# A change to a kernel

A Trainium2 kernel in raw Bass. Each change is traced through the code before it is run; then its result is given, and at the end why.

## The inputs

From the reference program:

~~~python
D_MODEL = 1024
BATCH = 1
SEQ = 512
DEPTH = 1
S5_GROUPS = 16
S5_GROUP_DIM = 16
S5_WIDTH = S5_GROUPS * S5_GROUP_DIM
S5_STATE = 64
S5_DT_MIN = 1e-3
S5_DT_MAX = 1e-1
MLSTM_HEADS = 4
MLSTM_HEAD_DIM = 96
MLSTM_WIDTH = MLSTM_HEADS * MLSTM_HEAD_DIM
MLSTM_CHUNK = 128
CONV_WIDTH = 4
FOX_HEADS = 6
FOX_HEAD_DIM = 64
FOX_WIDTH = FOX_HEADS * FOX_HEAD_DIM
FOX_BLOCK = 128
N_BRANCHES = 3
FFN_HIDDEN = -(-8 * D_MODEL // (3 * 256)) * 256
EPS = 1e-6
IN_SIZES = (S5_WIDTH,
            MLSTM_WIDTH,
            MLSTM_WIDTH,
            MLSTM_WIDTH,
            MLSTM_HEADS,
            MLSTM_HEADS,
            FOX_WIDTH,
            FOX_WIDTH,
            FOX_WIDTH,
            FOX_HEADS,
            N_BRANCHES * D_MODEL)
N_IN = S5_WIDTH + 3 * MLSTM_WIDTH + 2 * MLSTM_HEADS + 3 * FOX_WIDTH + FOX_HEADS + N_BRANCHES * D_MODEL
kernel_name = 'hybrid_s5_mlstm_fox_adaln'
~~~

The reference program's inputs, by name, type and shape:

~~~text
x: float32 [1, 512, 1024]
c: float32 [1, 1024]
mod_w: float32 [1, 1024, 6144]
mod_b: float32 [1, 6144]
norm1_g: float32 [1, 1024]
norm2_g: float32 [1, 1024]
w_in: float32 [1, 1024, 5646]
b_in: float32 [1, 5646]
s5_a_re: float32 [1, 16, 64]
s5_a_im: float32 [1, 16, 64]
s5_log_dt: float32 [1, 16]
s5_b_re: float32 [1, 16, 64, 16]
s5_b_im: float32 [1, 16, 64, 16]
s5_c_re: float32 [1, 16, 16, 64]
s5_c_im: float32 [1, 16, 16, 64]
s5_d: float32 [1, 256]
s5_w_glu: float32 [1, 256, 256]
mlstm_conv_w: float32 [1, 4, 384]
mlstm_conv_b: float32 [1, 384]
mlstm_wq: float32 [1, 4, 96, 96]
mlstm_wk: float32 [1, 4, 96, 96]
mlstm_norm_g: float32 [1, 384]
w_up_s5: float32 [1, 256, 1024]
w_up_mlstm: float32 [1, 384, 1024]
w_up_fox: float32 [1, 384, 1024]
w_out: float32 [1, 1024, 1024]
ffn_w1: float32 [1, 1024, 2816]
ffn_w3: float32 [1, 1024, 2816]
ffn_w2: float32 [1, 2816, 1024]
final_g: float32 [1024]
~~~

## The kernel

This version passes the check below. Parts that the changes do not touch are left out, as marked.

~~~python
import math
from contextlib import ExitStack
import concourse.bass as bass
from concourse import mybir
F32 = mybir.dt.float32
F32R = mybir.dt.float32r
I32 = mybir.dt.int32
ALU = mybir.AluOpType
ACT = mybir.ActivationFunctionType
AX = mybir.AxisListType
P = 128
D = 1024
KB = D // P
L = 512
NT = L // P
# ... lines 16 to 19 left out
NS5 = S5W // GD * NST // P
MH, MD = 4, 96
MW = MH * MD
FH, FD = 6, 64
FW = FH * FD
NEG = -1.0e30
MAGIC = 1.5 * 2.0 ** 23
TWO_PI = 2.0 * math.pi
C1 = 6.28125
C2 = 0.0019352436065673828
C3 = TWO_PI - C1 - C2
TURN = 6.2831850
OFF_MQK = S5W
OFF_MI = S5W + 3 * MW
OFF_MF = OFF_MI + MH
OFF_FQ = OFF_MF + MH
OFF_FF = OFF_FQ + 3 * FW
# ... lines 37 to 45 left out
V_N1, V_N2, V_MOD, V_BIN, V_CW, V_CB, V_NG, V_D = 0, 8, 16, 64, 108, 120, 123, 126
VB = {"u": 0, "mqk": 2, "mv": 5, "mo": 8, "fq": 11, "fk": 14, "fv": 17, "g": 20}
# ... lines 48 to 54 left out
PJ = [0, 512, 896, 1152]
def bcast(ap, n):
    return ap.unsqueeze(2).broadcast_to([ap.shape[0], ap.shape[1], n])
def build(nc, x, c, mod_w, mod_b, norm1_g, norm2_g, w_in, b_in, a_re, a_im, log_dt, b_re, b_im,
# ... lines 59 to 61 left out
    with es:
# ... lines 63 to 66 left out
        def sem(name):
            return es.enter_context(nc.semaphore(name))
# ... lines 69 to 76 left out
        ident = sm("ident", [P])
        negmask = sm("negmask", [P])
        ones = sm("ones", [P])
        vec = sm("vec", [P])
        s5c = sm("s5c", [P])
# ... lines 82 to 84 left out
        cf = sm("cf", [KB])
        sp = sm("sp", [26, NS5])
        bmask = sm("bmask", [2, 32])
        spi = sm("spi", [NS5], I32)
        th_hi_r = sm("th_hi_r", [NS5], F32R)
        fbias = sm("fbias", [1])
        bq8 = sm("bq8", [3])
        ngh = sm("ngh", [3])
        ssq = sm("ssq", [NT])
        rstd = sm("rstd", [NT])
# ... lines 95 to 99 left out
        ldt2 = sm("ldt2", [2])
        hb = sm("hb", [27])
# ... lines 102 to 113 left out
        modA = at("modA", [P, 4, 2 * D], F32, 7)
        raw = at("raw", [P, 4, KB, P], F32, 39)
# ... lines 116 to 133 left out
        xtok = at("xtok", [P, NT, D], F32, 115)
# ... lines 135 to 154 left out
        Z = X + 29.5
        vm = at("vm", [P, NT, MH, MD + 1], F32, Z)
        msq = at("msq", [P, NT, MW], F32, Z)
        mo = at("mo", [P, 3, L], F32, Z + 6.125)
# ... lines 159 to 164 left out
        modB = at("modB", [P, 4, 2 * D], F32, Z)
        fcum = at("fcum", [10, L], F32, Z + 36.125)
        rows1 = at("rows1", [P, P], F32, Z + 36.125)
        rows2 = at("rows2", [P, P], F32, Z + 36.625)
# ... lines 169 to 180 left out
        modrow = at("modrow", [1, 2, 512], F32, Z + 32.125)
# ... lines 182 to 210 left out
        ps = [es.enter_context(nc.psum_tensor(f"bank{i}", [P, 512], F32)) for i in range(8)]
        s_const = sem("constants_ready")
        s_zero = sem("zeroed_for_dma")
        s_rows = sem("rows2_loaded")
        s_rows1 = sem("rows1_loaded")
        s_ldt = sem("log_dt_repeated")
        s_x = [sem(f"x_loaded{i}") for i in range(NT)]
        s_mod0 = [sem(f"mod_first_loaded{i}") for i in range(KB)]
        s_small = sem("small_weights_loaded")
        s_s5w = sem("s5_weights_loaded")
        w_loaded = [sem(f"w_loaded{i}") for i in range(4)]
        w_hi = sem("w_hi_ready")
        w_lo = sem("w_lo_ready")
# ... lines 224 to 229 stand in the diff
        s_modd = sem("mod_first_summed_dve")
        s_mrow = sem("mod_row_done")
        s_mrowc = sem("mod_row_copied")
        s_mod1 = sem("mod_first_columns")
# ... lines 234 to 239 left out
        s_std = sem("std_ready")
        s_xn = sem("x_normalised")
# ... lines 242 to 247 left out
        s_scal = sem("s5_scalar_inputs")
        s_trig = sem("s5_trig")
# ... lines 250 to 282 left out
        s_pad = sem("padding_zeroed")
# ... lines 284 to 328 left out
        s_halfb = sem("scaled_biases_ready")
# ... lines 330 to 341 left out
        def win_cols(kind, i):
            c0 = COL0[kind] + P * i
            return w_in[:, c0:c0 + P].rearrange("(k p) n -> p k n", p=P)
        def row_view(v, r):
            return v.rearrange("(r n) -> r n", n=P) if r > 1 else v.rearrange("(r n) -> r n", r=1)
        ROWS1 = []
        row = 0
        for v, n in ((norm1_g, 8), (norm2_g, 8), (mod_b, 48), (b_in[0:OFF_MI], 11), (b_in[OFF_FQ:OFF_FF], 9),
                     (b_in[OFF_G:NIN], 24), (None, 12), (conv_b, 3), (norm_g, 3), (s5_d, 2)):
            ROWS1.append((conv_w.rearrange("t (i n) -> (t i) n", n=P) if v is None else row_view(v, n), n, row))
# ... lines 352 to 355 left out
        for s in range(S_F1):
            count[s % 4] += 16 * (3 if s == 0 or S_UP <= s < S_OUT else 1)
            SLOT_LOADS[s] = count[s % 4]
        for s in range(S_F1, S_F2 + 24):
# ... lines 360 to 366 stand in the diff
        KM_AT = (9, 12)
        Y5_AT = (14, 17)
        MQK_AT = [18 + 3 * h for h in range(MH)]
        FOX_AT = 31
        LATE = (2, 4, 3, 5)
# ... lines 372 to 375 left out
        BT_BANK = (2, 3, 4, 7)
        VIN_BANK = ((3, 4), (2, 7))
        Y5_BANK = (3, 4)
# ... lines 379 to 399 stand in the diff
            sp_.dma_start(raw[:, 2], win_cols(*A_CHUNKS[2])).then_inc(w_loaded[2], 16)
            for q, src in enumerate((c_re, c_im)):
                for dup in range(2):
                    sp_.dma_start(cdup[:, q, :, dup, :], src.rearrange("(i g) p n -> (g p) i n", g=8)
                                  ).then_inc(s_s5w, 16)
            sp_.wait_ge(s_zero, 2)
            for c0, n, at0 in ((OFF_MF, MH, 0), (OFF_FF, FH, MH), (OFF_MI, MH, 32)):
                sp_.dma_start(fbias[at0:at0 + n, :], b_in[c0:c0 + n].rearrange("(n a) -> n a", a=1)
                              ).then_inc(s_small, 16)
            sp_.dma_start(raw[:, 3], win_cols(*A_CHUNKS[3])).then_inc(w_loaded[3], 16)
            sp_.dma_start(wglu[:], w_glu.rearrange("(k p) n -> p k n", p=P)).then_inc(s_small, 16)
            sp_.wait_ge(s_pad, 2)
            for q, src in enumerate((wq, wk)):
                for e, (h, _, p0, p1, d0) in enumerate(HEAD_PARTS):
                    sp_.dma_start(wqk[p0:p1, 6 * q + e, :], src[h, d0:d0 + p1 - p0, :]).then_inc(s_small, 16)
            for s in range(4, NA):
                sp_.wait_ge(w_mm, s - 3)
                sp_.dma_start(raw[:, s % 4], win_cols(*A_CHUNKS[s])).then_inc(w_loaded[s % 4], 16)
# ... lines 418 to 429 left out
                for q in range(max(0, 3 * (s - SLAB_T)), min(32, 3 * (s - SLAB_T) + 3)):
# ... lines 431 to 434 left out
                    k, c0 = q % KB, LATE[q // KB] * D
                    sp_.dma_start(slab[:, q % 4], mod_w[k * P:(k + 1) * P, c0:c0 + D]).then_inc(s_slab[q % 4], 16)
            for e in range(2 * KB):
                s = S_UP + e
                sp_.wait_ge(w_mm, s - 3)
                if e < KB:
                    for w, k0, k1 in ((w_up_s5, 0, 2), (w_up_m, 2, 5), (w_up_f, 5, 8)):
                        sp_.dma_start(raw[:, s % 4, k0:k1, :],
                                      w[:, e * P:(e + 1) * P].rearrange("(k p) n -> p k n", p=P)
                                      ).then_inc(w_loaded[s % 4], 16)
                else:
                    n = e - KB
                    sp_.dma_start(raw[:, s % 4], w_out[:, n * P:(n + 1) * P].rearrange("(k p) n -> p k n", p=P)
                                  ).then_inc(w_loaded[s % 4], 16)
# ... lines 449 to 451 left out
            sp_.dma_start(gfin[:], final_g.rearrange("(a n) -> a n", a=1).broadcast_to([P, D])).then_inc(s_gf, 16)
            with sp_.Fori(0, NF // 2) as i:
                for u in range(4):
# ... lines 455 to 457 left out
                    sp_.dma_start(raw[:, s % 4],
                                  w[:, bass.ds(i * (2 * P) + (u // 2) * P, P)].rearrange("(k p) n -> p k n", p=P)
                                  ).then_inc(w_loaded[s % 4], 16)
            with sp_.Fori(0, 2) as i:
                for u in range(12):
# ... lines 463 to 466 left out
                    sp_.dma_start(raw[:, s % 4, 0:nk, :],
                                  w2[r0:r0 + nk * P, bass.ds(i * (4 * P) + n * P, P)].rearrange("(k p) n -> p k n", p=P)
                                  ).then_inc(w_loaded[s % 4], 16)
            for t in range(NT):
                sp_.wait_ge(s_oa, t + 1)
                sp_.wait_ge(s_ot, t + 1)
                sp_.dma_start(out[t * P:(t + 1) * P, :], otok[:, t]).then_inc(s_out, 16)
# ... lines 474 to 479 stand in the diff
            pool.wait_ge(s_const, 2)
            nc.gpsimd.affine_select(out=ident[:], in_=ident[:], compare_op=ALU.not_equal, fill=1.0, base=0,
                                    pattern=[[-1, P]], channel_multiplier=1).then_inc(s_const, 1)
            nc.gpsimd.affine_select(out=negmask[:], in_=negmask[:], compare_op=ALU.is_ge, fill=NEG, base=0,
                                    pattern=[[-1, P]], channel_multiplier=1).then_inc(s_const, 1)
            nc.gpsimd.memset(raw[:, 0], 0.0).then_inc(s_pad, 1)
            nc.gpsimd.iota(tpos[:], pattern=[[4, P]], base=0, channel_multiplier=0,
                           allow_small_or_imprecise_dtypes=True).then_inc(s_const, 1)
            nc.gpsimd.memset(wqk[:], 0.0).then_inc(s_pad, 1)
# ... lines 489 to 495 stand in the diff
            for h in range(MH):
                for j in range(NT):
                    pool.wait_ge(s_mp, NT * h + j + 1)
# ... lines 499 to 501 left out
            for e in range(2, 18):
                n = e - 11
                if n >= 1:
                    pool.wait_ge(s_sq, n + 1)
                    if n == 1:
                        T(sqa[:], sq[:, 0], sq[:, 1], ALU.add).then_inc(s_sqa, 1)
                    else:
                        pool.wait_ge(s_sqa, n - 1)
                        T(sqa[:], sqa[:], sq[:, n % 2], ALU.add).then_inc(s_sqa, 1)
            for k in H2_POOL:
                pool.wait_ge(s_hf, k + 1)
                T(h_lo[:, k], htm2[:, k % 4], h_hi[:, k].bitcast(F32), ALU.subtract).then_inc(s_hlop, 1)
            pool.wait_ge(s_alo, NF)
            for n in range(1, KB - 1):
                pool.wait_ge(s_sq, KB + n + 1)
                if n == 1:
                    T(sqa2[:], sq2[:, 0], sq2[:, 1], ALU.add).then_inc(s_sqa, 1)
                else:
                    pool.wait_ge(s_sqa, KB - 3 + n)
                    T(sqa2[:], sqa2[:], sq2[:, n % 2], ALU.add).then_inc(s_sqa, 1)
        @block.scalar
        def _(act):
            steps = [0]
            def link(ins):
                steps[0] += 1
# ... lines 527 to 538 stand in the diff
                act.wait_ge(s_x[t], 16)
                A(xnT[:, 2 * t:2 * t + 2, :].rearrange("p a b -> p (a b)"), xtok[:, t], ACT.Square,
                  accum_out=ssq[:, t:t + 1]).then_inc(s_ssq, 1)
# ... lines 542 to 550 stand in the diff
                link(A(tab_c[:], tab_c[:], ACT.Abs))
                A(tab_c[:], tab_c[:], ACT.Sin, bias=halfpi[:, 0:1], scale=-TURN).then_inc(s_tab, 1)
            def hi(s):
                act.wait_ge(w_loaded[s % 4], SLOT_LOADS[s])
                if s >= 4:
                    act.wait_ge(w_mm, s - 2)
                A(w_high(s), raw[:, s % 4], ACT.Copy).then_inc(w_hi, 1)
            def evac(s):
                kind, i = A_CHUNKS[s]
                src = ps[s % 2]
                act.wait_ge(w_mm, s + 1)
                if kind == "f":
                    act.wait_ge(s_small, 16 * 16)
                    A(fz[:], src[0:36, :], ACT.Identity, bias=fbias[0:36, 0:1]).then_inc(s_evac, 1)
# ... lines 565 to 567 left out
                if kind == "u":
                    A(uj[:, i], src[:].rearrange("p (c j) -> p j c", j=4), ACT.Identity, bias=b).then_inc(s_evac, 1)
                elif kind in ("mqk", "fk"):
                    dst = {"mqk": mqk, "fk": kf}[kind]
                    A(dst[:, i], src[:], ACT.Identity, bias=b).then_inc(s_evac, 1)
                elif kind in ("mv", "fv"):
# ... lines 574 to 576 left out
                    A(vtmp[:, v % 2], src[:], ACT.Identity, bias=b).then_inc(s_evac, 1)
                elif kind == "mo":
                    act.wait_ge(s_halfb, 4)
                    A(mo[:, i], src[:], ACT.Tanh, bias=hb[:, 24 + i:25 + i], scale=0.5).then_inc(s_evac, 1)
                elif kind == "fq":
                    act.wait_ge(s_pad, 4)
                    A(qpad[0:FD, 2 * i, :], src[0:FD, :], ACT.Identity, bias=bq8[0:FD, i:i + 1],
                      scale=FD ** -0.5)
                    A(qpad[FD:P, 2 * i + 1, :], src[FD:P, :], ACT.Identity,
                      bias=bq8[FD:P, i:i + 1], scale=FD ** -0.5).then_inc(s_evac, 1)
                else:
# ... lines 588 to 595 left out
                    A(gates[:, i], src[:], ACT.Tanh, bias=hb[:, i:i + 1], scale=0.5).then_inc(s_evac, 1)
            def v_copy(v):
                act.wait_ge(s_vt, v + 1)
                src = ps[6][:].rearrange("p (t n) -> p t n", n=P)
                if v >= 3:
# ... lines 601 to 607 stand in the diff
                    ins = A(vm[:, :, h, d0:d0 + c1 - c0], src[:, :, c0 - v * P:c1 - v * P], ACT.Copy)
                ins.then_inc(s_vc, 1)
            def fox_copy(n):
                t, h = divmod(n, FH)
# ... lines 612 to 615 left out
            def fox_exp(n):
                t, h = divmod(n, FH)
# ... lines 618 to 622 left out
                ln = P * (t + 1)
                A(pf[:, n % 2, 0:ln], ps[3 + n % 2][:, 0:ln], ACT.Exp, bias=nmx[:, n % 2:n % 2 + 1],
                  accum_out=rsum[:, n:n + 1]).then_inc(s_fe, 1)
            def fox_hi(t):
# ... lines 627 to 640 stand in the diff
                b, g = modc[:, k:k + 1], gs1[:, k:k + 1]
                if k % 2:
                    if k >= 3:
                        act.wait_ge(s_hlo, k - 1)
                    A(hs[:, 1], xnT[:, k], ACT.Identity, bias=b, scale=g).then_inc(s_hs, 1)
# ... lines 646 to 651 stand in the diff
                if 3 <= t < NA + 3:
                    evac(t - 3)
                if 11 <= t < 17:
                    v_copy(t - 11)
                if t == 7:
                    tables()
                if t == B_AT + 3:
# ... lines 659 to 664 left out
                    A(blocks[:, :, 0:3], blocks[:, :, 3:4].broadcast_to([P, 16, 3, 32]), ACT.Copy).then_inc(s_brep, 1)
# ... lines 666 to 681 left out
                if t in (10, 12, 14):
# ... lines 683 to 686 left out
                    A(ctmp[:], cx[:, ci], ACT.Tanh, scale=0.5).then_inc(s_convt, 1)
# ... lines 688 to 692 left out
                for h in range(MH):
                    a = MQK_AT[h]
                    if t == a + 3:
# ... lines 696 to 700 left out
                        A(qr[:, h % 2, :], ps[2][0:MD, :], ACT.Copy, scale=0.5).then_inc(s_mqkc, 1)
                        A(kr[:, h % 2, :], ps[5][0:MD, :], ACT.Copy, scale=0.5 * MD ** -0.5).then_inc(s_mqkc, 1)
# ... lines 703 to 707 left out
                for i in range(2):
                    if t == 33 + 2 * i:
                        act.wait_ge(s_glu, i + 1)
                        act.wait_ge(s_ymm, 2)
                        A(pb[:, i], ps[(2, 7)[i]][:], ACT.Tanh, scale=0.5).then_inc(s_glut, 1)
                if t == 36:
                    act.wait_ge(s_mvar, 1)
                    A(mrms[:], mrms[:], ACT.Sqrt, bias=epst[:, 0:1], scale=1.0 / MD).then_inc(s_mstd, 1)
                if t == 38:
                    act.wait_ge(s_y5, 2)
                    act.wait_ge(s_ms, NT * MH)
                    for i in range(2):
                        A(ys_hi[:, i].rearrange("p (c j) -> p j c", j=4), y5[:, i], ACT.Copy,
                          scale=0.5).then_inc(s_yhi, 1)
                if t == 42:
                    act.wait_ge(s_hm, 3)
                    for i in range(3):
                        A(ym_hi[:, i], hm[:, i], ACT.Identity, scale=ngh[:, i:i + 1]).then_inc(s_yhi, 1)
# ... lines 726 to 762 left out
            for n in range(S_F1 - 3 - S_OUT, KB):
                if n == KB - 1:
                    act.wait_ge(w_mm, S_F1 - 1)
                    for s in range(S_F1, S_F1 + 2):
                        act.wait_ge(w_loaded[s % 4], SLOT_LOADS[s])
                        A(whi4[:, s % 4], raw[:, s % 4], ACT.Copy).then_inc(w_hi, 1)
# ... lines 769 to 773 left out
            A(rstd[:], ps[5][:, 0:NT], ACT.Sqrt, bias=epst[:, 0:1], scale=1.0 / D).then_inc(s_std, 1)
            act.wait_ge(w_loaded[(S_F1 + 2) % 4], SLOT_LOADS[S_F1 + 2])
            A(whi4[:, (S_F1 + 2) % 4], raw[:, (S_F1 + 2) % 4], ACT.Copy).then_inc(w_hi, 1)
# ... lines 777 to 783 left out
            act.wait_ge(w_loaded[s % 4], SLOT_LOADS[s])
            act.wait_ge(w_mm, S_F1)
            A(whi4[:, s % 4], raw[:, s % 4], ACT.Copy).then_inc(w_hi, 1)
# ... lines 787 to 792 left out
            with act.Fori(0, NF // 2 - 1) as i:
                for u in range(2):
                    silu_pair(i, u)
                    for w in range(2):
                        s = S_F1 + 4 + 2 * u + w
                        act.wait_ge(w_loaded[s % 4], SLOT_LOADS[s] + i * 16)
                        act.wait_ge(w_mm, i * 4 + (s - 3))
                        A(whi4[:, s % 4], raw[:, s % 4], ACT.Copy).then_inc(w_hi, 1)
            def hi_w2(q):
                s = S_F2 + q
                nk = W2K[q % 3]
                act.wait_ge(w_loaded[s % 4], SLOT_LOADS[s])
                act.wait_ge(w_mm, s - 3)
                A(whi4[:, s % 4, 0:nk], raw[:, s % 4, 0:nk], ACT.Copy).then_inc(w_hi, 1)
# ... lines 807 to 828 left out
            A(rstd[:], ps[6][:, 8:8 + NT], ACT.Sqrt, bias=epst[:, 0:1], scale=1.0 / D).then_inc(s_std, 1)
            for t in range(NT):
                act.wait_ge(s_std, 4)
                act.wait_ge(s_og, t + 1)
                A(otok[:, t, 0:512], otok[:, t, 0:512], ACT.Copy, scale=rstd[:, t:t + 1]).then_inc(s_oa, 1)
        @block.vector
        def _(dve):
            V = nc.vector
            steps = [0]
            def link(ins):
                steps[0] += 1
                ins.then_inc(dve_step, 1)
                dve.wait_ge(dve_step, steps[0])
            V.memset(rows2[:], 0.0).then_inc(s_zero, 1)
            V.memset(fbias[:], 0.0).then_inc(s_zero, 1)
            V.memset(epst[:], EPS).then_inc(s_zero, 1)
            V.memset(halfpi[:], math.pi / 2).then_inc(s_zero, 1)
# ... lines 846 to 849 left out
            ins.then_inc(s_zero, 1)
            V.memset(warm2[:], 0.0).then_inc(s_act, 2)
            dve.wait_ge(s_rows, 16 * 5)
            V.tensor_copy(rows2[64:72, :].rearrange("i (g n) -> i g n", g=2),
# ... lines 854 to 862 stand in the diff
            def tt(o, a, b, op):
                link(V.tensor_tensor(o, a, b, op))
            def ts(o, a, s1, s2, op0, op1=None):
                link(V.tensor_scalar(o, a, s1, s2, op0, op1) if op1 is not None
# ... lines 867 to 913 stand in the diff
                ts(r, r, MAGIC, None, ALU.subtract)
# ... lines 915 to 928 stand in the diff
                ts(c_(CM1), c_(T1), -2.0, None, ALU.mult)
                tt(c_(T1), c_(MAG), c_(CM1), ALU.mult)
                tt(c_(PP), c_(EM1), c_(T1), ALU.add)
                tt(c_(QQ), c_(MAG), c_(SN), ALU.mult)
                tt(c_(T1), are, are, ALU.mult)
                tt(c_(T2), aim, aim, ALU.mult)
                tt(c_(DEN), c_(T1), c_(T2), ALU.add)
                link(V.reciprocal(c_(DEN), c_(DEN)))
                tt(c_(T1), c_(PP), are, ALU.mult)
                tt(c_(T2), c_(QQ), aim, ALU.mult)
                tt(c_(CR), c_(T1), c_(T2), ALU.add)
                tt(c_(CR), c_(CR), c_(DEN), ALU.mult)
                tt(c_(T1), c_(QQ), are, ALU.mult)
                tt(c_(T2), c_(PP), aim, ALU.mult)
                tt(c_(CI), c_(T1), c_(T2), ALU.subtract)
                tt(c_(CI), c_(CI), c_(DEN), ALU.mult)
                ts(c_(NCI), c_(CI), -1.0, None, ALU.mult)
                ts(c_(NAI), c_(QQ), -1.0, None, ALU.mult)
                ts(c_(AR), c_(PP), 1.0, None, ALU.add)
# ... lines 948 to 955 left out
            def b_block(j):
                if j == 3:
                    dve.wait_ge(s_s5w, 16 * 6)
                    link(times(bbar[:], bsrc[:], CR, CI, NCI, bx, by, GD))
                else:
                    link(times(bbar[:], bbar[:], AR, QQ, NAI, bx, by, GD))
                V.tensor_tensor(bpad[:, :, :, j].rearrange("n q i g p -> n (q i) g p"),
                                bbar[:].rearrange("n q i p -> n (q i) p").unsqueeze(2).broadcast_to([P, 16, 2, GD]),
                                bmask[:, 0].rearrange("n (g p) -> n g p", p=GD).unsqueeze(1).broadcast_to([P, 16, 2, GD]),
                                ALU.mult).then_inc(s_bpad, 1)
            def c_masked():
                dve.wait_ge(s_ct, 1)
                dve.wait_ge(s_bpad, 4)
                for q in range(2):
                    V.tensor_tensor(dall[:, q, :, 0, :], ps[5][:, 256 * q:256 * q + 256].rearrange("n (i p) -> n i p", p=32),
                                    bmask[:, q].unsqueeze(1).broadcast_to([P, NS5, 32]), ALU.mult).then_inc(s_ctc, 1)
# ... lines 972 to 996 stand in the diff
                                   op0=ALU.add, op1=ALU.mult).then_inc(s_modc, 1)
            dve.wait_ge(s_modc, 2)
            dve.wait_ge(s_xnc, KB)
            for k in range(KB):
# ... lines 1001 to 1008 left out
                V.tensor_tensor(h_lo[:, k], hs[:, k % 2], h_hi[:, k].bitcast(F32), ALU.subtract).then_inc(s_hlo, 1)
            lo(2)
            lo(3)
            def s5_rotate(ut):
# ... lines 1013 to 1024 left out
                V.tensor_tensor(pp[:, 1], pp[:, 1], pq[:, 1], ALU.subtract).then_inc(s_rot, 1)
# ... lines 1026 to 1064 left out
            def m_rows():
# ... lines 1066 to 1071 left out
                V.tensor_copy(sel[32:42, :], ident[32:42, 32:42]).then_inc(s_rows_m, 1)
# ... lines 1073 to 1094 left out
            def m_weight(h):
                for j in range(NT):
                    dve.wait_ge(s_ms, NT * h + j + 1)
                    dve.wait_ge(s_me, NT * h + j + 1)
                    b, c0 = m_bank[j]
# ... lines 1100 to 1127 left out
            def nft_row(t):
# ... lines 1129 to 1140 left out
                V.tensor_tensor(nft[32:42, t % 2, 0:ln], v, n_hi.bitcast(F32), ALU.subtract).then_inc(s_nft, 1)
# ... lines 1142 to 1150 left out
            def fox_out(t):
                dve.wait_ge(s_fe, FH * (t + 1))
                link(V.reciprocal(rinv[:, FH * t:FH * t + FH], rsum[:, FH * t:FH * t + FH]))
                dve.wait_ge(s_fv, FH * (t + 1))
# ... lines 1155 to 1158 left out
                V.tensor_tensor(fo[:].rearrange("p (h n) -> p h n", n=FD),
                                ps[6][:, 0:FW].rearrange("p (h n) -> p h n", n=FD),
                                bcast(rinv[:, FH * t:FH * t + FH], FD), ALU.mult).then_inc(s_fo, 1)
# ... lines 1162 to 1165 left out
            def fox_lo(t):
                dve.wait_ge(s_yhi, 5 + t + 1)
                sl = slice(t * P, (t + 1) * P)
                V.tensor_tensor(yf_lo[:, :, sl], fox[:, :, sl], yf_hi[:, :, sl].bitcast(F32),
                                ALU.subtract).then_inc(s_ylo, 1)
            def merge_lo(n):
                dve.wait_ge(s_mhi, n + 1)
                V.scalar_tensor_tensor(out=m_lo[:, n], in0=mt[n % 2][:, 0], scalar=0.5,
                                       in1=m_hi[:, n].bitcast(F32), op0=ALU.mult,
                                       op1=ALU.subtract).then_inc(s_mlo, 1)
# ... lines 1176 to 1204 left out
            def late_columns(g):
# ... lines 1206 to 1210 left out
                if LATE[g] == 4:
                    dve.wait_ge(s_late, g + 1)
                    V.scalar_tensor_tensor(out=gs2[:], in0=modc[:, 32:40], scalar=1.0, in1=vec[:, V_N2:V_N2 + 8],
                                           op0=ALU.add, op1=ALU.mult).then_inc(s_gs2, 1)
            for t in range(1, S_F1):
# ... lines 1216 to 1219 left out
                if t in (39, 42, 45):
                    fox_out((t - 39) // 3)
                if t in (41, 44):
                    fox_out_copy((t - 41) // 3)
# ... lines 1224 to 1234 stand in the diff
                if t == 4:
                    b_block(1)
                    b_block(0)
                if t == C_AT + 2:
# ... lines 1239 to 1290 left out
                if t == 38:
                    for i in range(2):
                        dve.wait_ge(s_yhi, i + 1)
                        V.scalar_tensor_tensor(out=ys_lo[:, i].rearrange("p (c j) -> p j c", j=4), in0=y5[:, i],
                                               scalar=0.5,
                                               in1=ys_hi[:, i].bitcast(F32).rearrange("p (c j) -> p j c", j=4),
                                               op0=ALU.mult, op1=ALU.subtract).then_inc(s_ylo, 1)
# ... lines 1298 to 1302 left out
                if t == 42:
                    for i in range(3):
                        dve.wait_ge(s_yhi, 2 + i + 1)
                        V.scalar_tensor_tensor(out=ym_lo[:, i], in0=hm[:, i], scalar=ngh[:, i:i + 1],
                                               in1=ym_hi[:, i].bitcast(F32), op0=ALU.mult,
                                               op1=ALU.subtract).then_inc(s_ylo, 1)
# ... lines 1309 to 1340 left out
            def lo4(s):
                dve.wait_ge(w_hi, s + 1)
                V.tensor_tensor(wlo[:, s % 4], raw[:, s % 4], whi4[:, s % 4].bitcast(F32),
                                ALU.subtract).then_inc(w_lo, 1)
# ... lines 1345 to 1355 left out
            dve.wait_ge(s_std, 2)
            V.reciprocal(rstd[:], rstd[:]).then_inc(s_rr, 1)
# ... lines 1358 to 1370 left out
            def act_product(n, u, dst):
# ... lines 1372 to 1376 left out
                V.tensor_tensor(dst(a_lo), aa[:, u], dst(a_hi).bitcast(F32), ALU.subtract).then_inc(s_alo, 1)
            with dve.Fori(0, NF // 2 - 1) as i:
                for u in range(2):
                    n = i * 2 + u
                    act_product(n, u, lambda a: a[:, bass.ds(n, 1), :].rearrange("p a b -> p (a b)"))
                    for w in range(2):
                        s = S_F1 + 4 + 2 * u + w
                        dve.wait_ge(w_hi, i * 4 + (s + 1))
                        V.tensor_tensor(wlo[:, s % 4], raw[:, s % 4], whi4[:, s % 4].bitcast(F32),
                                        ALU.subtract).then_inc(w_lo, 1)
            def lo_w2(q):
# ... lines 1388 to 1390 left out
                V.tensor_tensor(wlo[:, s % 4, 0:nk], raw[:, s % 4, 0:nk], whi4[:, s % 4, 0:nk].bitcast(F32),
                                ALU.subtract).then_inc(w_lo, 1)
# ... lines 1393 to 1410 left out
            dve.wait_ge(s_std, 3)
            V.reciprocal(rstd[:], rstd[:]).then_inc(s_std, 1)
            dve.wait_ge(s_std, 4)
            for t in range(NT):
                dve.wait_ge(s_fin, NT + t + 1)
                V.scalar_tensor_tensor(out=otok[:, t, 512:D], in0=ps[FBANK[NT + t]][:], scalar=rstd[:, t:t + 1],
                                       in1=gfin[:, 512:D], op0=ALU.mult, op1=ALU.mult).then_inc(s_ot, 1)
        @block.tensor
        def _(pe):
            mm = nc.tensor.matmul
            tr = nc.tensor.transpose
            def split_mm(dst, w_h, w_l, m_h, m_l, first, last):
                mm(dst, w_h, m_l, start=first, stop=False)
                mm(dst, w_h, m_h, start=False, stop=False)
                return mm(dst, w_l, m_h, start=False, stop=last)
            pe.wait_ge(s_const, 5)
# ... lines 1427 to 1444 stand in the diff
                    pe.wait_ge(s_xnc, k - 3)
                for t in range(NT):
                    ins = tr(ps[k % 4][:, t * P:(t + 1) * P], xtok[:, t, k * P:(k + 1) * P], ident[:])
                ins.then_inc(s_xt, 1)
            def keep_clock(n):
# ... lines 1450 to 1466 stand in the diff
                pe.wait_ge(s_bpad, 4)
                for j in range(4):
                    ins = tr(ps[BT_BANK[g]][:, j * P:(j + 1) * P],
                             bpad[:, q, 4 * ut + j].rearrange("n j g p -> n (j g p)"), ident[:])
# ... lines 1471 to 1481 stand in the diff
                    for ut in range(2):
                        c0 = (2 * q + ut) * P
                        ins = tr(ps[5][:, c0:c0 + P], cdup[:, q, ut].rearrange("p a b -> p (a b)"), ident[:])
                ins.then_inc(s_ct, 1)
            def s5_in(ut):
# ... lines 1487 to 1489 left out
                for i in range(4 * ut, 4 * ut + 4):
                    for q in range(2):
                        ins = mm(ps[VIN_BANK[ut][q]][:, (i % 4) * P:(i % 4 + 1) * P], bT[:, q, i, :], u4[:, i],
# ... lines 1493 to 1542 left out
            def m_scores(h):
# ... lines 1544 to 1555 left out
                for j in range(NT):
                    b, c0 = {0: (3, 0), 1: (4, 0), 3: (4, 384), 2: (7, 0)}[j]
                    mm(ps[b][:, c0:c0 + L - P * j], kr[:, h % 2, j * P:(j + 1) * P], qr[:, h % 2, j * P:L],
                       start=True, stop=True).then_inc(s_ms, 1)
            def m_numerators(h):
                pe.wait_ge(s_mk, NT * (h + 1))
                pe.wait_ge(s_pad, 3)
                if h < MH - 1:
                    pe.wait_ge(s_mqkc, 2 * (h + 2))
                for t in range(NT):
                    for j in range(t + 1):
                        c0 = PJ[j] + P * (t - j)
# ... lines 1568 to 1866 left out
~~~

## The check

Each version is built for the chip and then run in the instruction-level simulator with its race detector on. The run must end, and the outputs must be finite and agree with the reference within bounds. A version can fail by a data race, a semaphore race, a deadlock, NaN or inf, wrong values, a read of memory that it has not written, or a refusal by the build. The simulator fills memory that was never written with NaN and refuses most reads of bytes that still belong to an earlier tile.

## Change 1, to the kernel above

~~~diff
--- before.py
+++ after.py
@@ -224,6 +224,7 @@
         w_mm = sem("w_chunk_multiplied")
         act_step = sem("act_step")
         dve_step = sem("dve_step")
+        pool_step = sem("pool_step")
         t_rows = sem("rows_transposed")
         t_cols = sem("columns_copied")
         s_cf = sem("silu_c_ready")
@@ -360,7 +361,8 @@
             SLOT_LOADS[s] = SLOT_LOADS[s - 4] + 16
         assert S_F1 % 4 == 1 and S_F2 % 4 == 1
         (DT, MAG, EM1, ANG, TH, KQ, SN, SH, CM1, PP, QQ, DEN, CR, CI, T1, T2, THP, TLO, POL,
-         T3, AR, NAI, NCI, M4) = range(24)
+         T3, AR, NAI, NCI, M4, PT) = range(25)
+        DVE_COLS = 1536
         C_AT, B_AT = 4, 5
         ANG_AT = {1: (0,), 2: (1, 2, 3), 5: (4, 5, 6, 7)}
         VIN_AT = (8, 10)
@@ -379,21 +381,19 @@
         FBANK = (0, 1, 2, 3, 7, 4, 5, 0)
         @block.sync
         def _(sp_):
-            sp_.wait_ge(s_zero, 1)
-            sp_.dma_start(rows2[96:104, :], row_view(c[0], 8)).then_inc(s_rows, 16)
-            sp_.dma_start(rows2[0:8, :], a_re.rearrange("(i g) n -> i (g n)", g=2)).then_inc(s_rows, 16)
-            sp_.dma_start(rows2[32:40, :], a_im.rearrange("(i g) n -> i (g n)", g=2)).then_inc(s_rows, 16)
-            sp_.dma_start(ldt2[64:72, :], log_dt.rearrange("(i g) -> i g", g=2)).then_inc(s_rows, 16)
-            sp_.dma_start(rows2[104:112, :].rearrange("i (j n) -> i j n", n=32),
-                          s5_d.rearrange("(i n) -> i n", n=32).unsqueeze(1).broadcast_to([NS5, 4, 32])
-                          ).then_inc(s_rows, 16)
-            for src, n, r in ROWS1[5:]:
-                sp_.dma_start(rows1[r:r + n, :], src).then_inc(s_rows1, 16)
             for t in range(NT):
                 sp_.dma_start(xtok[:, t], x[t * P:(t + 1) * P, :]).then_inc(s_x[t], 16)
             for k in range(KB):
                 sp_.dma_start((modA, modB)[k // 4][:, k % 4], mod_w[k * P:(k + 1) * P, 0:2 * D]
                               ).then_inc(s_mod0[k], 16)
+                if k == 2:
+                    for src, n, r in ROWS1[5:]:
+                        sp_.dma_start(rows1[r:r + n, :], src).then_inc(s_rows1, 16)
+                if k == 5:
+                    sp_.wait_ge(s_pad, 1)
+                    for c0, n, at0 in ((OFF_MF, MH, 0), (OFF_FF, FH, MH), (OFF_MI, MH, 32)):
+                        sp_.dma_start(raw[:, 0, :, at0:at0 + n],
+                                      w_in[:, c0:c0 + n].rearrange("(k p) n -> p k n", p=P)).then_inc(w_loaded[0], 16)
             sp_.dma_start(raw[:, 1], win_cols(*A_CHUNKS[1])).then_inc(w_loaded[1], 16)
             sp_.dma_start(bsrc[:, 0], b_re.rearrange("(i g) n p -> (g n) i p", g=2)).then_inc(s_s5w, 16)
             sp_.dma_start(bsrc[:, 1], b_im.rearrange("(i g) n p -> (g n) i p", g=2)).then_inc(s_s5w, 16)
@@ -474,6 +474,7 @@
             sp_.wait_ge(s_out, 16 * NT)
         @block.gpsimd
         def _(pool):
+            steps = [0]
             nc.gpsimd.memset(ident[:], 0.0).then_inc(s_const, 1)
             nc.gpsimd.memset(negmask[:], 0.0).then_inc(s_const, 1)
             nc.gpsimd.memset(ones[:], 1.0).then_inc(s_const, 1)
@@ -489,7 +490,59 @@
             T = nc.gpsimd.tensor_tensor
             nc.gpsimd.memset(hkr[:], 0.0).then_inc(s_const, 1)
             nc.gpsimd.memset(sst[:, :, :, 0:1], 0.0).then_inc(s_const, 1)
-            pool.wait_ge(s_mod1, 2)
+            def link(ins):
+                steps[0] += 1
+                ins.then_inc(pool_step, 1)
+                pool.wait_ge(pool_step, steps[0])
+            def c_(n):
+                return sp[:, n]
+            are, aim, ldt = s5c[:, 0:8], s5c[:, 32:40], s5c[:, 64:72]
+            def tt(o, a, b, op):
+                link(T(o, a, b, op))
+            def ts(o, a, s1, s2, op0, op1=None):
+                link(nc.gpsimd.tensor_scalar(o, a, s1, s2, op0, op1) if op1 is not None
+                     else nc.gpsimd.tensor_scalar(o, a, s1, None, op0))
+            def stt(o, a, s1, b, op0, op1):
+                link(nc.gpsimd.scalar_tensor_tensor(out=o, in0=a, scalar=s1, in1=b, op0=op0, op1=op1))
+            def exact_exp(o, om1, src):
+                ln2_hi, ln2_lo = 0.693359375, math.log(2.0) - 0.693359375
+                ts(c_(T1), src, -200.0, 200.0, ALU.max, ALU.min)
+                ts(c_(KQ), c_(T1), 1.0 / math.log(2.0), MAGIC, ALU.mult, ALU.add)
+                ts(c_(KQ), c_(KQ), MAGIC, None, ALU.subtract)
+                stt(c_(T1), c_(KQ), -ln2_hi, c_(T1), ALU.mult, ALU.add)
+                stt(c_(T1), c_(KQ), -ln2_lo, c_(T1), ALU.mult, ALU.add)
+                ts(c_(POL), c_(T1), 1.0 / math.factorial(8), None, ALU.mult)
+                for n in range(7, 0, -1):
+                    stt(c_(POL), c_(POL), 1.0 / math.factorial(n), c_(T1), ALU.add, ALU.mult)
+                ts(c_(KQ), c_(KQ), 127.0, 0.0, ALU.add, ALU.max)
+                ts(spi[:], c_(KQ), 255.0, float(2 ** 23), ALU.min, ALU.mult)
+                two_k = spi[:].bitcast(F32)
+                stt(o, c_(POL), 1.0, two_k, ALU.add, ALU.mult)
+                if om1 is not None:
+                    tt(om1, c_(POL), two_k, ALU.mult)
+                    stt(om1, two_k, -1.0, om1, ALU.add, ALU.add)
+            pool.wait_ge(t_cols, 1)
+            exact_exp(c_(DT), None, ldt)
+            tt(c_(T3), c_(DT), are, ALU.mult)
+            exact_exp(c_(MAG), c_(EM1), c_(T3))
+            tt(c_(ANG), c_(DT), aim, ALU.mult)
+            ts(c_(KQ), c_(ANG), 1.0 / TWO_PI, MAGIC, ALU.mult, ALU.add)
+            ts(c_(KQ), c_(KQ), MAGIC, None, ALU.subtract)
+            for part in (C1, C2, C3):
+                stt(c_(ANG), c_(KQ), -part, c_(ANG), ALU.mult, ALU.add)
+            nc.gpsimd.tensor_scalar(c_(TH), c_(ANG), -3.1415925, 3.1415925, ALU.max, ALU.min).then_inc(s_scal, 1)
+            pool.wait_ge(s_scal, 1)
+            ts(c_(THP), c_(TH), 1.0 / TWO_PI, None, ALU.mult)
+            link(nc.gpsimd.tensor_copy(th_hi_r[:], c_(THP)))
+            f_hi = th_hi_r[:].bitcast(F32)
+            ts(c_(TLO), f_hi, -C1, None, ALU.mult)
+            tt(c_(TLO), c_(TLO), c_(TH), ALU.add)
+            for part in (C2, C3):
+                stt(c_(TLO), f_hi, -part, c_(TLO), ALU.mult, ALU.add)
+            ts(c_(TLO), c_(TLO), 1.0 / TWO_PI, None, ALU.mult)
+            tt(c_(M4), c_(MAG), c_(MAG), ALU.mult)
+            T(c_(M4), c_(M4), c_(M4), ALU.mult).then_inc(s_scal, 1)
+            pool.wait_ge(s_mod1, 4)
             pool.wait_ge(s_hlo, KB)
             nc.gpsimd.memset(vm[:, :, :, MD], 1.0).then_inc(s_pad, 1)
             nc.gpsimd.memset(qpad[:], 0.0).then_inc(s_pad, 1)
@@ -527,12 +580,16 @@
                 ins.then_inc(act_step, 1)
                 act.wait_ge(act_step, steps[0])
             A = nc.scalar.activation
+            act.wait_ge(s_zero, 1)
+            act.dma_start(rows2[96:104, :], row_view(c[0], 8)).then_inc(s_rows, 16)
+            act.dma_start(rows2[0:8, :], a_re.rearrange("(i g) n -> i (g n)", g=2)).then_inc(s_rows, 16)
+            act.dma_start(rows2[32:40, :], a_im.rearrange("(i g) n -> i (g n)", g=2)).then_inc(s_rows, 16)
+            act.dma_start(ldt2[64:72, :], log_dt.rearrange("(i g) -> i g", g=2)).then_inc(s_rows, 16)
+            act.dma_start(rows2[104:112, :].rearrange("i (j n) -> i j n", n=32),
+                          s5_d.rearrange("(i n) -> i n", n=32).unsqueeze(1).broadcast_to([NS5, 4, 32])
+                          ).then_inc(s_rows, 16)
             for src, n, r in ROWS1[:5]:
                 act.dma_start(rows1[r:r + n, :], src).then_inc(s_rows1, 16)
-            act.wait_ge(s_pad, 1)
-            for c0, n, at0 in ((OFF_MF, MH, 0), (OFF_FF, FH, MH), (OFF_MI, MH, 32)):
-                act.dma_start(raw[:, 0, :, at0:at0 + n],
-                              w_in[:, c0:c0 + n].rearrange("(k p) n -> p k n", p=P)).then_inc(w_loaded[0], 16)
             act.wait_ge(t_cols, 1)
             A(cf[:], s5c[:, 96:104], ACT.Silu).then_inc(s_cf, 1)
             for t in range(NT):
@@ -542,9 +599,6 @@
             act.wait_ge(s_ssq, NT)
             act.wait_ge(s_zero, 4)
             A(rstd[:], ssq[:], ACT.Sqrt, bias=epst[:, 0:1], scale=1.0 / D).then_inc(s_std, 1)
-            act.wait_ge(s_scal, 1)
-            A(sp[:, SN], sp[:, TH], ACT.Sin).then_inc(s_trig, 1)
-            A(sp[:, SH], sp[:, TH], ACT.Sin, scale=0.5).then_inc(s_trig, 1)
             def tables():
                 act.wait_ge(s_ang, NS5)
                 A(tab_s[:], tab_c[:], ACT.Sin, scale=TURN).then_inc(s_tab, 1)
@@ -601,7 +655,7 @@
                     A(vf[:, :, (v - 3) * P:(v - 2) * P], src, ACT.Copy).then_inc(s_vc, 1)
                     return
                 if v == 0:
-                    act.wait_ge(s_mod1, 2)
+                    act.wait_ge(s_mod1, 4)
                 cuts = sorted({v * P, (v + 1) * P} | {m for m in range(0, MW, MD) if v * P < m < (v + 1) * P})
                 for c0, c1 in zip(cuts, cuts[1:]):
                     h, d0 = divmod(c0, MD)
@@ -627,14 +681,13 @@
                 act.wait_ge(s_foc, t + 1)
                 A(yf_hi[:, :, t * P:(t + 1) * P], fox[:, :, t * P:(t + 1) * P], ACT.Copy).then_inc(s_yhi, 1)
             def row_copy(n):
-                act.wait_ge(s_mrow, n + 1)
+                act.wait_ge(s_mrow, 1)
                 A(modrow[:, n, :], ps[4 + n][0:1, :], ACT.Copy).then_inc(s_mrowc, 1)
             for k in range(KB):
                 act.wait_ge(s_xt, k + 1)
                 A(xnT[:, k], ps[k % 4][:], ACT.Copy).then_inc(s_xnc, 1)
-            row_copy(0)
+            hi(0)
             row_copy(1)
-            hi(0)
             hi(1)
             act.wait_ge(s_modc, 2)
             for k in range(KB):
@@ -646,6 +699,9 @@
                 A(h_hi[:, k], xnT[:, k], ACT.Identity, bias=b, scale=g).then_inc(s_hhi, 1)
             hi(2)
             hi(3)
+            act.wait_ge(s_scal, 1)
+            A(sp[:, SN], sp[:, TH], ACT.Sin).then_inc(s_trig, 1)
+            A(sp[:, SH], sp[:, TH], ACT.Sin, scale=0.5).then_inc(s_trig, 1)
             for t in range(1, S_F1):
                 if t >= 4:
                     hi(t)
@@ -854,9 +910,16 @@
                           bcast(ldt2[64:72, :], NST)).then_inc(s_ldt, 1)
             dve.wait_ge(t_rows, 1)
             V.tensor_copy(s5c[:], ps[4][:, 0:P]).then_inc(t_cols, 1)
-            dve.wait_ge(t_rows, 2)
-            V.tensor_copy(vec[:], ps[5][:, 0:P]).then_inc(t_cols, 1)
-            dve.wait_ge(t_cols, 2)
+            def vectors():
+                dve.wait_ge(t_rows, 2)
+                V.tensor_copy(vec[:], ps[6][:, 0:P]).then_inc(t_cols, 1)
+                dve.wait_ge(t_cols, 2)
+                fq0 = V_BIN + VB["fq"]
+                V.tensor_scalar(bq8[:], vec[:, fq0:fq0 + 3], FD ** -0.5, None, ALU.mult).then_inc(s_halfb, 1)
+                V.tensor_scalar(ngh[:], vec[:, V_NG:V_NG + 3], 0.5, None, ALU.mult).then_inc(s_halfb, 1)
+                g0, o0 = V_BIN + VB["g"], V_BIN + VB["mo"]
+                V.tensor_scalar(hb[:, 0:24], vec[:, g0:g0 + 24], 0.5, None, ALU.mult).then_inc(s_halfb, 1)
+                V.tensor_scalar(hb[:, 24:27], vec[:, o0:o0 + 3], 0.5, None, ALU.mult).then_inc(s_halfb, 1)
             def c_(n):
                 return sp[:, n]
             are, aim, ldt = s5c[:, 0:8], s5c[:, 32:40], s5c[:, 64:72]
@@ -867,47 +930,7 @@
                      else V.tensor_scalar(o, a, s1, None, op0))
             def stt(o, a, s1, b, op0, op1):
                 link(V.scalar_tensor_tensor(out=o, in0=a, scalar=s1, in1=b, op0=op0, op1=op1))
-            def exact_exp(o, om1, src):
-                ln2_hi, ln2_lo = 0.693359375, math.log(2.0) - 0.693359375
-                ts(c_(T1), src, -200.0, 200.0, ALU.max, ALU.min)
-                ts(c_(KQ), c_(T1), 1.0 / math.log(2.0), MAGIC, ALU.mult, ALU.add)
-                ts(c_(KQ), c_(KQ), MAGIC, None, ALU.subtract)
-                stt(c_(T1), c_(KQ), -ln2_hi, c_(T1), ALU.mult, ALU.add)
-                stt(c_(T1), c_(KQ), -ln2_lo, c_(T1), ALU.mult, ALU.add)
-                ts(c_(POL), c_(T1), 1.0 / math.factorial(8), None, ALU.mult)
-                for n in range(7, 0, -1):
-                    stt(c_(POL), c_(POL), 1.0 / math.factorial(n), c_(T1), ALU.add, ALU.mult)
-                ts(c_(KQ), c_(KQ), 127.0, None, ALU.add)
-                ts(spi[:], c_(KQ), 0.0, 255.0, ALU.max, ALU.min)
-                ts(spi[:], spi[:], 23, None, ALU.logical_shift_left)
-                two_k = spi[:].bitcast(F32)
-                stt(o, c_(POL), 1.0, two_k, ALU.add, ALU.mult)
-                if om1 is not None:
-                    tt(om1, c_(POL), two_k, ALU.mult)
-                    stt(om1, two_k, -1.0, om1, ALU.add, ALU.add)
-            exact_exp(c_(DT), None, ldt)
-            dve.wait_ge(s_std, 1)
-            link(V.reciprocal(rstd[:], rstd[:]))
-            for t in range(NT):
-                V.tensor_scalar(xtok[:, t], xtok[:, t], rstd[:, t:t + 1], None, ALU.mult).then_inc(s_xn, 1)
-            tt(c_(T3), c_(DT), are, ALU.mult)
-            exact_exp(c_(MAG), c_(EM1), c_(T3))
-            tt(c_(ANG), c_(DT), aim, ALU.mult)
-            ts(c_(KQ), c_(ANG), 1.0 / TWO_PI, MAGIC, ALU.mult, ALU.add)
-            ts(c_(KQ), c_(KQ), MAGIC, None, ALU.subtract)
-            for part in (C1, C2, C3):
-                stt(c_(ANG), c_(KQ), -part, c_(ANG), ALU.mult, ALU.add)
-            V.tensor_scalar(c_(TH), c_(ANG), -3.1415925, 3.1415925, ALU.max, ALU.min).then_inc(s_scal, 1)
-            dve.wait_ge(s_scal, 1)
-            ts(c_(THP), c_(TH), 1.0 / TWO_PI, None, ALU.mult)
-            link(V.tensor_copy(th_hi_r[:], c_(THP)))
             f_hi = th_hi_r[:].bitcast(F32)
-            ts(c_(TLO), f_hi, -C1, None, ALU.mult)
-            tt(c_(TLO), c_(TLO), c_(TH), ALU.add)
-            for part in (C2, C3):
-                stt(c_(TLO), f_hi, -part, c_(TLO), ALU.mult, ALU.add)
-            V.tensor_scalar(c_(TLO), c_(TLO), 1.0 / TWO_PI, None, ALU.mult).then_inc(s_scal, 1)
-            dve.wait_ge(s_scal, 2)
             def angles(i):
                 r = tab_c[:, i]
                 ts(r, tpos[:], sp[:, THP, i:i + 1], MAGIC, ALU.mult, ALU.add)
@@ -915,14 +938,6 @@
                 stt(r, tpos[:], f_hi[:, i:i + 1], r, ALU.mult, ALU.subtract)
                 stt(r, tpos[:], sp[:, TLO, i:i + 1], r, ALU.mult, ALU.add)
                 V.tensor_scalar(r, r, -0.5, 0.5, ALU.max, ALU.min).then_inc(s_ang, 1)
-            tt(c_(M4), c_(MAG), c_(MAG), ALU.mult)
-            tt(c_(M4), c_(M4), c_(M4), ALU.mult)
-            fq0 = V_BIN + VB["fq"]
-            V.tensor_scalar(bq8[:], vec[:, fq0:fq0 + 3], FD ** -0.5, None, ALU.mult).then_inc(s_halfb, 1)
-            V.tensor_scalar(ngh[:], vec[:, V_NG:V_NG + 3], 0.5, None, ALU.mult).then_inc(s_halfb, 1)
-            g0, o0 = V_BIN + VB["g"], V_BIN + VB["mo"]
-            V.tensor_scalar(hb[:, 0:24], vec[:, g0:g0 + 24], 0.5, None, ALU.mult).then_inc(s_halfb, 1)
-            V.tensor_scalar(hb[:, 24:27], vec[:, o0:o0 + 3], 0.5, None, ALU.mult).then_inc(s_halfb, 1)
             def coefficients():
                 dve.wait_ge(s_trig, 2)
                 tt(c_(T1), c_(SH), c_(SH), ALU.mult)
@@ -972,25 +987,35 @@
             def c_power(k):
                 dve.wait_ge(s_ctc, k + 1)
                 times(dall[:, :, :, k], dall[:, :, :, k - 1], AR, NAI, QQ, dx, dy, 32).then_inc(s_ctc, 1)
-            shift = modA[:, 0, 0:D]
+            dve.wait_ge(t_cols, 1)
             dve.wait_ge(s_cf, 1)
-            dve.wait_ge(s_mod0[0], 16)
-            ts(shift, shift, cf[:, 0:1], None, ALU.mult)
-            for k in range(1, KB):
+            for k in range(KB):
+                if k == 1:
+                    dve.wait_ge(s_std, 1)
+                    link(V.reciprocal(rstd[:], rstd[:]))
+                    for t in range(NT):
+                        V.tensor_scalar(xtok[:, t], xtok[:, t], rstd[:, t:t + 1], None, ALU.mult).then_inc(s_xn, 1)
+                if k == 3:
+                    vectors()
                 dve.wait_ge(s_mod0[k], 16)
-                ins = V.scalar_tensor_tensor(out=shift, in0=(modA, modB)[k // 4][:, k % 4, 0:D],
-                                             scalar=cf[:, k:k + 1], in1=shift, op0=ALU.mult, op1=ALU.add)
-                if k < KB - 1:
-                    link(ins)
-                else:
-                    ins.then_inc(s_modd, 1)
+                for c0, c1 in ((0, 512), (512, 1024), (1024, DVE_COLS)) if k == KB - 1 else ((0, DVE_COLS),):
+                    part, slab0 = modA[:, 0, c0:c1], (modA, modB)[k // 4][:, k % 4, c0:c1]
+                    if k == 0:
+                        link(V.tensor_scalar(part, slab0, cf[:, 0:1], None, ALU.mult))
+                    else:
+                        ins = V.scalar_tensor_tensor(out=part, in0=slab0, scalar=cf[:, k:k + 1], in1=part,
+                                                     op0=ALU.mult, op1=ALU.add)
+                        if k < KB - 1:
+                            link(ins)
+                        else:
+                            ins.then_inc(s_modd, 1)
             def lo(s):
                 dve.wait_ge(w_hi, s + 1)
                 V.tensor_tensor(wlo[:, s % 4], raw[:, s % 4], w_high(s).bitcast(F32),
                                 ALU.subtract).then_inc(w_lo, 1)
             lo(0)
             lo(1)
-            dve.wait_ge(s_mod1, 2)
+            dve.wait_ge(s_mod1, 4)
             V.tensor_tensor(modc[:, 0:16], ps[7][:, 0:16], vec[:, V_MOD:V_MOD + 16], ALU.add).then_inc(s_modc, 1)
             dve.wait_ge(s_modc, 1)
             V.scalar_tensor_tensor(out=gs1[:], in0=modc[:, 8:16], scalar=1.0, in1=vec[:, V_N1:V_N1 + 8],
@@ -1224,11 +1249,13 @@
                 if t >= 4:
                     lo(t)
                 if t == 1:
-                    coefficients()
+                    dve.wait_ge(s_scal, 2)
                     dve.wait_ge(s_const, 6)
                 if t in ANG_AT:
                     for i in ANG_AT[t]:
                         angles(i)
+                if t == 1:
+                    coefficients()
                 if t == 3:
                     b_block(3)
                     b_block(2)
@@ -1427,18 +1454,17 @@
             pe.wait_ge(s_rows, 80)
             pe.wait_ge(s_ldt, 1)
             tr(ps[4][:, 0:P], rows2[:], ident[:]).then_inc(t_rows, 1)
-            pe.wait_ge(s_rows1, 16 * len(ROWS1))
-            tr(ps[5][:, 0:P], rows1[:], ident[:]).then_inc(t_rows, 1)
+            def turn_vectors():
+                pe.wait_ge(s_rows1, 16 * len(ROWS1))
+                tr(ps[6][:, 0:P], rows1[:], ident[:]).then_inc(t_rows, 1)
             def mod_rows(k):
                 pe.wait_ge(s_cf, 1)
-                pe.wait_ge(t_cols, 2)
+                pe.wait_ge(t_cols, 1)
                 pe.wait_ge(s_mod0[k], 16)
-                for n in range(2):
-                    ins = mm(ps[4 + n][0:1, :], cf[:, k:k + 1],
-                             (modA, modB)[k // 4][:, k % 4, D + 512 * n:D + 512 * n + 512],
-                             start=(k == 0), stop=(k == KB - 1))
-                    if k == KB - 1:
-                        ins.then_inc(s_mrow, 1)
+                ins = mm(ps[5][0:1, :], cf[:, k:k + 1], (modA, modB)[k // 4][:, k % 4, DVE_COLS:2 * D],
+                         start=(k == 0), stop=(k == KB - 1))
+                if k == KB - 1:
+                    ins.then_inc(s_mrow, 1)
             def x_transposes(k):
                 pe.wait_ge(s_xn, NT)
                 if k >= 4:
@@ -1450,17 +1476,16 @@
                 for _ in range(n):
                     mm(ps[6][:, 0:2 * P], ident[:], ones[:].unsqueeze(1).broadcast_to([P, 2, P]),
                        start=True, stop=True)
-            def mod_scale_columns():
-                for n in range(2):
-                    pe.wait_ge(s_mrowc, n + 1)
-                    for i in range(4):
-                        ins = mm(ps[7][:, KB + 4 * n + i:KB + 4 * n + i + 1], modrow[:, n, i * P:(i + 1) * P],
-                                 ones[0:1, 0:1], start=True, stop=True)
+            def mod_columns(part):
+                pe.wait_ge(s_modd, part + 1)
+                for i in range(4 * part, 4 * part + 4):
+                    ins = mm(ps[7][:, i:i + 1], modA[:, 0, i * P:(i + 1) * P], ones[:, 0:1], start=True, stop=True)
                 ins.then_inc(s_mod1, 1)
-            def mod_shift_columns():
-                pe.wait_ge(s_modd, 1)
-                for i in range(KB):
-                    ins = mm(ps[7][:, i:i + 1], modA[:, 0, i * P:(i + 1) * P], ones[:, 0:1], start=True, stop=True)
+            def mod_row_columns():
+                pe.wait_ge(s_mrowc, 1)
+                for i in range(4):
+                    ins = mm(ps[7][:, 12 + i:13 + i], modrow[:, 1, i * P:(i + 1) * P], ones[0:1, 0:1],
+                             start=True, stop=True)
                 ins.then_inc(s_mod1, 1)
             def b_transposes(g):
                 q, ut = divmod(g, 2)
@@ -1471,11 +1496,16 @@
                 ins.then_inc(s_bt, 1)
             for k in range(KB):
                 mod_rows(k)
-                if k < 4:
-                    x_transposes(2 * k)
-                    x_transposes(2 * k + 1)
-            mod_scale_columns()
-            mod_shift_columns()
+                if k == 1:
+                    turn_vectors()
+                if 1 <= k < 5:
+                    x_transposes(2 * k - 2)
+                    x_transposes(2 * k - 1)
+            mod_columns(0)
+            mod_columns(1)
+            mod_row_columns()
+            mod_columns(2)
+            keep_clock(2)
             def c_transposes():
                 pe.wait_ge(s_s5w, 16 * 6)
                 for q in range(2):
~~~

### Trace

1. Hunks in order.
 - Adds semaphore `pool_step`, column name `PT` (index 24) and `DVE_COLS = 1536`.
 - SP drops the `rows2`/`ldt2` loads, issues `ROWS1[5:]` after `k == 2`, and takes over the `raw[:, 0]` loads after `k == 5`.
 - Pool gains the scalar chain on `sp`, `spi`, `th_hi_r`, with `s_scal`; its later wait becomes `s_mod1` 4.
 - ACT takes the five `s_rows` loads. Both `Sin` calls move behind `hi(3)`, `row_copy(0)` goes, and `hi(0)` moves ahead of `row_copy(1)`.
 - DVE gets `vectors()` on `ps[6]`, loses the scalar chain, and sums 1536 modulation columns in `modA[:, 0]`, with three `s_modd` increments.
 - DVE runs `angles` before `coefficients` at `t == 1`.
 - PE: `turn_vectors` into `ps[6]`, one row product into `ps[5]`, four `s_mod1` increments, reordered x transposes, `keep_clock(2)`.

2. Names and space. `sp` is `[26, NS5]`, so index 24 fits. No buffer is added. `PT` is not used in printed lines.

3. Loads. `rows2` is cleared by DVE's first instruction, which raises `s_zero` to 1; ACT waits for that before its DMAs. Five DMAs give 80, matching `s_rows` 80 on PE and `16 * 5` on DVE. `ROWS1` has ten entries, five on ACT and five on SP: 160, as PE waits. Its rows add to 8+8+48+11+9+24+12+3+3+2 = 128, so `rows1` is wholly written. `modB` ends at Z+32 and `rows1` starts at Z+36.125, so the interleaved loads are disjoint.

4. Could the gate loads outrun the clearing of `raw[:, 0]`? SP has `wait_ge(s_pad, 1)`, and the first `s_pad` increment is that memset. The three DMAs reach 48 on `w_loaded[0]`, the value `SLOT_LOADS[0]` holds. `hi(0)` waits for 48. The ACT wait that was removed has no other printed purpose.

5. Pool chain, producers. `s5c` is read after `t_cols` 1, its DVE copy. Each `tt`, `ts` and `stt` waits on `pool_step` before the next, which also meets the Trainium skill's warning (GPSIMD Engine Reference) that consecutive Pool instructions are no barrier between cores. The unlinked `TH` write is followed by `wait_ge(s_scal, 1)`. The last `M4` product follows a linked one, so `s_scal` 2 covers `TLO`, `THP`, `M4`, `MAG` and `EM1`.

6. Pool arithmetic. The old shift is replaced by `ts(spi[:], c_(KQ), 255.0, float(2 ** 23), ALU.min, ALU.mult)`. For k=0, KQ is 127 and the product is 127·2^23, the bits of 1.0. The maximum is 255·2^23 = 2139095040, below 2^31. An integer up to 255 times a power of two is exact in fp32, so the int32 conversion is exact. The input was floored at 0 one line earlier. All operands are SBUF, so the PSUM ban on GPSIMD is met. The Trainium skill does not list `scalar_tensor_tensor` for this engine; no printed line decides whether the build objects.

7. Consumers of the chain. ACT waits `s_scal` 1 before reading `TH` and writing `SN`, `SH`, which Pool never writes. DVE waits `s_scal` 2 before `angles(0)`, then `coefficients` waits `s_trig` 2. DVE writes `T1` and `CM1` only then, after Pool's last linked use. No DVE use of these columns remains before that wait.

8. Modulation sums. For k=0 DVE writes `modA[:, 0, 0:1536]` while PE reads `modA[:, 0, 1536:2048]`: disjoint bytes. k=1 and k=6 are one linked pass each. k=7 makes three pieces, taking `s_modd` to 1, 2, 3, each accumulating onto linked k=6 data. `mod_columns(0)`, `(1)`, `(2)` wait 1, 2, 3 and fill `ps[7]` columns 0–3, 4–7, 8–11. PE row columns 1536:2048 form 512 values in `ps[5]`, copied to `modrow[:, 1]`, then to columns 12–15. Together 16 columns and four `s_mod1` increments, as DVE, ACT and Pool now wait for. No column is missing.

9. Is accumulation in `ps[5]` disturbed? The transpose of `rows1` now targets `ps[6]`; x transposes use banks 0 to 3. Nothing else writes bank 5 between k=0 and k=7. `c_transposes` writes it later, after PE waited `s_mrowc` 1, so ACT's read has ended.

10. Bank 6. PE writes at k=1 and raises `t_rows` to 2; DVE reads in `vectors()` at k=3. `keep_clock(2)` rewrites the bank after `mod_columns(2)`, whose `s_modd` 3 comes from DVE instructions behind that read. DVE passed `t_cols` 2 before them, so the copy was complete.

11. Does the new order cycle? PE issues k=0, k=1, `turn_vectors`, then waits `s_xn` 4. at k=1 needs `s_std`, from ACT, which needs `t_cols`, x and `s_ssq`. DVE at k=3 needs `t_rows` 2, already issued ahead of that PE wait. PE at k=3 runs x transposes 4, 5 waiting `s_xnc` 1, 2; k=4 runs 6, 7 waiting 3, 4. ACT supplies these without needing modulation results. Pool reaches `s_scal` 1 and 2 before its `s_mod1` wait, and ACT waits for them after the `hs`/`h_hi` work. No loop closes.

12. Readers of `vec`. ACT's gates, biases and `gs1` come after `s_modc` 2, which DVE issues behind `vectors()`; `hb` has `s_halfb` 4. Removing `t_cols` 2 from PE harms nothing, since the transpose of `rows1` no longer uses bank 5, which `mod_rows` writes, and the reuse of bank 6 is ordered as in step 10.

13. `hi(0)` and `lo(0)` used to follow the end of all PE row products through `s_mrow`. Now `hi(0)` follows only `s_xt` 8, PE through k=4, and `lo(0)` also follows DVE's own k=7. Could their destinations share bytes with `modA` or `modB`, still read by PE for k=5 to 7? The placements of `w_high` and `wlo` are left out, so this stays open. `hi(1)` retains the `s_mrow` wait. `vm` over `modB` is cleared by Pool after `s_mod1` 4, which PE issues after its reads.

14. Forecast. The counts, bank reuse and chain order hold. The riskiest new access is Pool's production of `sp` columns for DVE and ACT, closed by `dve.wait_ge(s_scal, 2)` and `act.wait_ge(s_scal, 1)`. Residual risks are the unprinted weight placement with the weaker `hi(0)` ordering, and build acceptance of the Pool fused operation. A pass is the likelier result.

Verdict before the run: it passes the check (chance of passing: 75 in 100).

### Result

The version was refused by the build.

~~~text
ValueError: I-634: Engine Pool is invalid for TensorScalarPtr instruction. Must be DVE. A scalar_tensor_tensor runs only on the Vector engine (DVE), and the compiler refuses the program. Use nc.vector.scalar_tensor_tensor
  line 475, in build: @block.gpsimd
  line 525, in _: exact_exp(c_(DT), None, ldt)
  line 512, in exact_exp: stt(c_(T1), c_(KQ), -ln2_hi, c_(T1), ALU.mult, ALU.add)
  line 506, in stt: link(nc.gpsimd.scalar_tensor_tensor(out=o, in0=a, scalar=s1, in1=b, op0=op0, op1=op1))
~~~

## Trying a fix

The build refuses `nc.gpsimd.scalar_tensor_tensor` on Pool: line 506 is inside the new Pool helper `stt`, reached from line 512 in `exact_exp` and line 525 in the block. Step 6 left this very question open. The three `ts` calls ahead of line 512 were accepted; the first fused call was not. Every later `stt` in the Horner loop, the angle reduction and the `TLO` sums would meet the same refusal. The change set it off by moving DVE's chain to Pool with its fused form. A repair that keeps the chain on Pool has to compute `(a op0 s1) op1 b` from operations Pool accepts, with an intermediate that does not overwrite `b`. The helper is the one place that mends all calls, and the unused column `PT` can hold the intermediate.

~~~diff
--- before.py
+++ after.py
@@ -504,5 +504,6 @@
                      else nc.gpsimd.tensor_scalar(o, a, s1, None, op0))
             def stt(o, a, s1, b, op0, op1):
-                link(nc.gpsimd.scalar_tensor_tensor(out=o, in0=a, scalar=s1, in1=b, op0=op0, op1=op1))
+                ts(c_(PT), a, s1, None, op0)
+                tt(o, c_(PT), b, op1)
             def exact_exp(o, om1, src):
                 ln2_hi, ln2_lo = 0.693359375, math.log(2.0) - 0.693359375
~~~

Each fused call becomes a `tensor_scalar` into `PT` and a `tensor_tensor` out of it, both linked, so reads and reuse of `PT` are ordered and `pool_step` counts itself. Column 24 fits the 26 of `sp`, and aliased outputs such as `T1` and `om1` are read before being overwritten. Operation order and fp32 intermediates stay the same. The remaining risk is the earlier `hi(0)` against unprinted weight placement; a pass is likelier. Chance of passing: 82 in 100.

The patched version passed the check.

The run confirms that the build accepts the two-part helper and that waits and values hold in simulation; the patched version was not run on a chip. The patch cures the fault: the refused instruction is gone and the chain stays on Pool. It gives up only the fused form, at one more linked instruction per call. The pass also shows no race from the earlier `hi(0)`; its placement was not examined.

## Why change 1 failed

A `scalar_tensor_tensor` runs only on the Vector engine; the rule comes from the build's message. Before the change the same helper read `V.scalar_tensor_tensor`, and that engine is what protected these lines. `tensor_scalar` and `tensor_tensor` carry no such restriction in this build.

On a chip. The build refuses this version, so no program exists and nothing reaches a chip.

The trace in hindsight. Step 6 met the deciding instruction and left it open: "no printed line decides whether the build objects." Step 14 then counted that as a residual risk and forecast a pass.

The legality of each opcode on the new engine had to be settled before arithmetic or ordering, because the build comes first. Two things in the printed change pointed at it. The old helper was on the Vector engine. Step 2 also noted that `PT` "is not used in printed lines" and stopped there: a new scratch column with no user is what a two-instruction `stt` on Pool would need, and the patched version uses it so. That was a hint, not proof.

Step 13's open question about the bytes behind `hi(0)` did not produce this result, and the patched version passes with that ordering unchanged. Step 12 calls `gs1` one of ACT's readers "of `vec`"; DVE computes `gs1` from `vec`, and ACT only reads `gs1`. Step 13 says that Pool clears `vm`; the printed line `nc.gpsimd.memset(vm[:, :, :, MD], 1.0)` writes 1.0 into its last column only. Step 11 has ACT wait for `s_scal` 1 and 2; its printed wait is `act.wait_ge(s_scal, 1)`, and it is DVE that waits for 2.

To carry over. When a chain of instructions moves from the Vector engine to Pool, check every opcode in its helpers for legality on Pool before checking waits or arithmetic; `scalar_tensor_tensor` is refused there, while `tensor_scalar` and `tensor_tensor` built in the patched version.
